# A change to a kernel

A Trainium2 kernel in Tile. Each change is traced through the code before it is run; then its result is given, and at the end why.

## The inputs

From the reference program:

~~~python
D_MODEL = 1024
BATCH = 1
SEQ = 512
DEPTH = 2
HEAD_DIM = 64
ATT_HEADS = 6
CONV_GROUPS = 4
RWKV_HEADS = 6
ATT_W = ATT_HEADS * HEAD_DIM
CONV_W = CONV_GROUPS * HEAD_DIM
RWKV_W = RWKV_HEADS * HEAD_DIM
D_MIX = ATT_W + CONV_W + RWKV_W
DIFF_HALF = HEAD_DIM // 2
CONV_K = 3
DECAY_LORA = 64
ICLR_LORA = 64
GATE_LORA = 128
RWKV_SPLITS = (RWKV_W, RWKV_W, RWKV_W, DECAY_LORA, ICLR_LORA, GATE_LORA)
RWKV_COLS = 3 * RWKV_W + DECAY_LORA + ICLR_LORA + GATE_LORA
N_IN = 3 * ATT_W + 3 * CONV_W + RWKV_COLS
D_FF = 4 * D_MODEL
Q_BLOCK = 128
NORM_EPS = 1e-6
GN_EPS = 64e-5
kernel_name = 'hymba_diffattn_shortconv_rwkv7'
_drawn_inputs = setup_inputs
def setup_inputs(seed: int = 0) -> dict:
    key = jax.random.key(seed)
    ks = iter(jax.random.split(key, 32))
    f32 = jnp.float32
    nrm = lambda shape, scale: jax.random.normal(next(ks), shape, f32) * scale
    uni = lambda shape: jax.random.uniform(next(ks), shape, f32)
    L = DEPTH
    return {
        'x': nrm((BATCH, SEQ, D_MODEL), 1.0),
        'norm_mix_g': 1.0 + nrm((L, D_MODEL), 0.02),
        'w_in': nrm((L, D_MODEL, N_IN), D_MODEL ** -0.5),
        'lam_q1': nrm((L, DIFF_HALF), 0.1),
        'lam_k1': nrm((L, DIFF_HALF), 0.1),
        'lam_q2': nrm((L, DIFF_HALF), 0.1),
        'lam_k2': nrm((L, DIFF_HALF), 0.1),
        'subln_g': 1.0 + nrm((L, HEAD_DIM), 0.02),
        'conv_w': nrm((L, CONV_K, CONV_W), CONV_K ** -0.5),
        'shift_mu': uni((L, RWKV_COLS)),
        'rwkv_w0': -6.0 + 5.0 * uni((L, RWKV_W)),
        'rwkv_w_up': nrm((L, DECAY_LORA, RWKV_W), 0.1 * DECAY_LORA ** -0.5),
        'rwkv_a0': nrm((L, RWKV_W), 0.1),
        'rwkv_a_up': nrm((L, ICLR_LORA, RWKV_W), 0.5 * ICLR_LORA ** -0.5),
        'rwkv_g_up': nrm((L, GATE_LORA, RWKV_W), GATE_LORA ** -0.5),
        'rwkv_k_k': 0.85 + nrm((L, RWKV_W), 0.02),
        'rwkv_k_a': 1.0 + nrm((L, RWKV_W), 0.02),
        'rwkv_r_k': nrm((L, RWKV_HEADS, HEAD_DIM), 0.1),
        'lnx_g': 1.0 + nrm((L, RWKV_W), 0.02),
        'lnx_b': nrm((L, RWKV_W), 0.02),
        'w_out': nrm((L, D_MIX, D_MODEL), D_MIX ** -0.5),
        'norm_mlp_g': 1.0 + nrm((L, D_MODEL), 0.02),
        'w_mlp_up': nrm((L, D_MODEL, D_FF), D_MODEL ** -0.5),
        'w_mlp_down': nrm((L, D_FF, D_MODEL), D_FF ** -0.5),
        'final_norm_g': 1.0 + nrm((D_MODEL,), 0.02),
    }
def setup_inputs(seed=0):
    import zlib
    import numpy as np
    out = dict(_drawn_inputs(seed))
    spreads = {}
    factors = {'lam_q1': 4.0,
     'subln_g': 4.887,
     'rwkv_w_up': 8.0,
     'rwkv_a0': 3.852,
     'rwkv_k_k': 5.642,
     'rwkv_k_a': 6.025,
     'lnx_g': 8.0,
     'lnx_b': 7.828,
     'final_norm_g': 2.87}
    for name, (base, spread) in spreads.items():
        noise = np.random.default_rng([zlib.crc32(name.encode()), seed]).standard_normal(out[name].shape)
        drawn = base * np.exp(spread * noise) if base else spread * noise
        out[name] = __import__('jax').numpy.asarray(drawn.astype(out[name].dtype))
    for name, factor in factors.items():
        out[name] = (out[name] * factor).astype(out[name].dtype)
    return out
~~~

## The kernel

This version passes the check below. Parts that the changes do not touch are left out, as marked.

~~~python
import math
from contextlib import ExitStack
import numpy as np
import concourse.bass as bass
import concourse.tile as tile
from concourse import mybir
from concourse._compat import with_exitstack
F32 = mybir.dt.float32
F32R = mybir.dt.float32r
BF16 = mybir.dt.bfloat16
I32 = mybir.dt.int32
U8 = mybir.dt.uint8
AF = mybir.ActivationFunctionType
ALU = mybir.AluOpType
AX = mybir.AxisListType
PSUM = bass.MemoryType.PSUM
L = 2
D = 1024
S = 512
P = 128
NK = D // P
NB = S // P
C = 64
NCH = S // C
HD = 64
ATT_H = 6
EPS = 1e-6
GN_EPS = 64e-5
DECAY = math.exp(-0.5)
N_KG = 4
NG_IN = 26
NG_OUT = 8
NG_UP = 32
NG_DN = 32
K_ORD = (0, 5, 3, 1, 6, 4, 2, 7)
OUT_CUT = (4, 8)
PLAN = ((24, 18, 15, 0, 3, 21, 6, 25, 1, 19, 16, 4, 22, 7, 20, 17, 2, 5, 11, 13, 8, 12, 9, 14, 23, 10),
        (24, 18, 25, 15, 0, 6, 3, 21, 19, 1, 16, 11, 4, 7, 22, 2, 20, 17, 5, 9, 13, 12, 8, 23, 14, 10))
HEAD = (24, 18, 15)
MIX = 3
NUP = 3
SIDE = ("xyxyyyxyyxxyyxxxyyyxxxyyyyxxy",
        "xxxxxyxxyyyyyxyxxyyyyyyxyxyyy")
SIDED = [("f", i) for i in range(1, NK)] + [(k, t) for k in "kbcpne" for t in range(3)] + [(k, i) for k in "zy" for i in range(2)]
OWN = (0, 5)
LO = ("xxxxxxyxyxyyyxxxyyyyyxyxxyyyyyyyxxxxyyyyxyyyyxxyxxxyyyyyyyyyyxxxxyyxxxxxxy",
      "xyxyyxxxyyxxyyxyxxyxyyxyyyyyyxxxyyyxyxyyyyyyyxxxxxyyyyyyyyyyxyxyxxxxyyxxyy")
ORDER = (
# ... lines 49 to 55 left out
         "B m A2 r A S B m B A2 S B r4 m2 B m2 A2 r2 S B2 S2 m r B r2 w m2 B R2 S4 R m3 y A d m S m3 A R S2 A2 R A2 R5 m5 R3 w A3 R2 m3 A y R2 A2 m3 "
         "A R2 A2 R m3 R2 m3 d w y R3 m R2 d S R m4 S m2 S R2 m4 S2 B w y d S5 B m3 B s3 m4 A S R m5 S2 w R A S2 B y A m4 s3 R m S d A m2 B2 A m5 B3 "
         "s2 B2 w S4 s T2 s x S s S s m3 B T d B m s B2 T m4 s B m3 s2 S m3 B2 w S m2 s x m B2 m2 S2 B4 m d s B m5 B w T B m3 s S2 m B2 s2 T2 m4 B2 s "
         "m x d B T m2 B3 s2 w m2 T s m2 x m B s B m2 S T B T s T d S m3 B m2 B s B s2 T w C s2 m4 s B C3 T2 B3 m s3 m5 s B2 m C B y m3 R w y s m3 B2 "
         "m2 R3 d2 B T2 S3 s m3 B S T2 m s3 w s m3 B2 S y S R2 C2 B2 C2 m4 s2 d s C T2 C m2 R B C2 S2 B3 s T m C m2 s5 m4 B3 w B s C B y C s4 m3 B m "
         "d B2 m4 B2 s5 B w B2 m2 S m B3 m2 U S2 m4 S B x d B3 m3 B S B S3 w m B m2 B3 m2 B m S4 m3 B2 m4 B S2 w S B m2 S2 B3 y2 S B3 m S d2 m3 B S "
         "U2 m3 S2 m3 U B S3 B2 w S T B S3 B S T m2 T2 m3 B3 S B T B y T B2 d T2 t T2 m5 B m2 C t w m3 t T m2 y C B T C S T2 d m4 S m t3 T4 m3 w m B "
# ... lines 63 to 80 left out
         "C3 m s2 B S m2 B s2 B m B2 S s w S2 s2 B2 m2 s m T s m s B2 m T2 m4 s2 m y d B m3 w B3 T m4 x B3 d m4 B5 m3 s m3 w m2 s2 m T s2 m5 y B m w "
         "y m3 d2 m3 B2 T2 s T3 s5 B m2 B s3 B T10 s B m3 s4 m2 T m s2 C2 m s3 C T B m2 B4 C w y S C2 B2 S m4 C m2 C B2 S2 d C2 B4 C B m2 w y S2 B2 S "
         "B2 m3 B2 S m d B m3 S3 B S m3 w B S3 m3 B S y S m B2 m S3 d B m B4 m2 B S m S m3 T B S2 B2 S B w B2 m2 y d S m S B T2 m B2 m3 B m3 B m3 T2 "
         "S B3 S2 B T w y B T U d T3 B t U2 B3 t T3 m5 t m2 B3 U2 B S T m5 T3 t3 w B S2 m T m2 T x d T2 m4 T t2 m3 t2 m3 w t V m2 t2 m2 x m2 t2 m2 d "
# ... lines 85 to 91 left out
SLOTS = (
# ... lines 93 to 164 left out
NG = NG_IN + NG_OUT + NG_UP + NG_DN
N_ONE = 4
WHOLE = 5
PT = 1
N_TWO = (NG_UP - N_ONE) // 2
MID = tuple(range(N_ONE)) + tuple(N_ONE + i + N_TWO * j for i in range(N_TWO) for j in range(2))
C_GMIX, C_GMLP, C_SUB, C_CONV, C_MU = 0, 8, 16, 17, 23
C_A0, C_KK, C_KA, C_RK, C_LG, C_LB = 34, 37, 40, 43, 46, 49
C_W0 = 52
N_PRM = 55
K_ID, K_RUN, K_GM, K_LV = 0, 128, 256, 384
K_M16 = K_LV + C
K_BO2 = K_M16 + C
N_CST = K_BO2 + 2
K_CENT, K_BONE = N_CST, N_CST + P
K_CAUS = N_CST + 2 * P
# ... lines 181 to 199 left out
def drive(work, order):
    for run in order.split():
        for _ in range(int(run[1:] or 1)):
            if next(work[run[0]], True) is None:
                raise RuntimeError("a step before what it needs: " + run)
    left = dict(work)
    while left:
        for k in list(left):
            if next(left[k], left) is left:
                del left[k]
class Pool:
    turn, base, table = {}, {}, {}
    def __init__(self, pool, name):
        self.pool, self.name = pool, name
    def tile(self, shape, dtype, tag, name, bufs=1):
        if bufs > 1 and SLOTS[0]:
            key = self.name + "/" + tag
            left = self.table.get(key)
            i = (self.base.get(key, 0) + left.pop() if left else self.turn.get(key, 0)) % bufs
            self.turn[key] = i + 1
            tag, bufs = f"{tag}.{i}", 1
        return self.pool.tile(shape, dtype, tag=tag, bufs=bufs, name=name)
    @classmethod
    def begin(cls, l):
        cls.base = {k: v for k, v in cls.turn.items() if k[:2] != "mp"}
        w = SLOTS[l].split()
        cls.table = {(k if k[:2] != "mp" else f"mp{l}" + k[2:]): [int(c) for c in reversed(v)] for k, v in zip(w[::2], w[1::2])}
    @classmethod
    def end(cls):
        if any(cls.table.values()):
            raise RuntimeError("tiles missing")
        cls.table = {}
@with_exitstack
def tile_trunk(ctx: ExitStack, tc: tile.TileContext, xT, wts, prm_d, cst_d, lora_d, gup_d, lam_d, fin_d, out):
    nc = tc.nc
    act, dve, pool = nc.scalar, nc.vector, nc.gpsimd
    def side(l, k, t):
        return dve if SIDE[l][SIDED.index((k, t))] == "x" else pool
    class Tensor:
        prev = None
        def matmul(self, *a, **k):
            ins = nc.tensor.matmul(*a, **k)
            self.prev = ins.ins
            return ins
        def transpose(self, *a, **k):
            ins = nc.tensor.transpose(*a, **k)
            self.prev = ins.ins
            return ins
    pe = Tensor()
    Pool.turn, Pool.table = {}, {}
    cp = Pool(ctx.enter_context(tc.tile_pool(name="cp", bufs=1)), "cp")
    wp = Pool(ctx.enter_context(tc.tile_pool(name="wp", bufs=2)), "wp")
    ps = Pool(ctx.enter_context(tc.tile_pool(name="ps", bufs=2, space=PSUM)), "ps")
    dp = Pool(ctx.enter_context(tc.tile_pool(name="dp", bufs=2, space=bass.MemoryType.DRAM)), "dp")
    def psum(tag, bufs, name):
        return ps.tile([P, 512], F32, tag=tag, bufs=bufs, name=name)
    prm = [cp.tile([P, N_PRM], F32, tag=f"prm{l}", name=f"prm{l}") for l in range(L)]
    nc.scalar.dma_start(prm[0], prm_d[0])
    x = [cp.tile([P, S], F32, tag=f"x{j}", name=f"x{j}") for j in range(NK)]
    xv = xT.rearrange("(j p) s -> j p s", p=P)
    cst = cp.tile([P, N_CST], F32, tag="cst", name="cst")
    fin = cp.tile([P, NK], F32, tag="fin", name="fin")
    caus = cp.tile([P, S], F32, tag="caus", name="caus")
    ident = cst[:, K_ID:K_ID + P]
    runs = cst[:, K_RUN:K_RUN + P].bitcast(U8)
    exact = cp.tile([P, 2, P], F32R, tag="exact", name="exact")
# ... lines 266 to 268 left out
    fixed = cp.tile([P, 9], F32, tag="ones1", name="ones1")
    ones1, mhalf, gn_eps = [fixed[:, i:i + 1] for i in range(3)]
    dve.memset(ones1, 1.0)
    pool.memset(mhalf, -0.5)
    pool.memset(gn_eps, GN_EPS)
    rr0 = cp.tile([P, NB], F32, tag="rr", bufs=2, name="rr0")
    WB = 3
    lean = [False]
    spare, turn = [None], [0]
    def weights(g, k0=0, k1=NK, home=None):
        for a in range(k0, k1, 4):
            n = min(4, k1 - a)
            turn[0] += 1
            if home is None and spare[0] and turn[0] % (WB + 1) == 0:
                pool_, tags, bufs = spare[0], ("raw4", "whi4", "wlo4"), 1
            else:
                pool_, tags, bufs = wp, ("raw", "whi", "wlo"), WB
            raw = pool_.tile([P, 4, P], F32, tag=tags[0], bufs=bufs, name=f"raw{g}_{a}")
            nc.sync.dma_start(raw[:, :n].rearrange("p k c -> p (k c)"), wts[g, :, a * P:(a + n) * P])
            if home is None:
                hi, lo = [pool_.tile([P, 4, P], F32R, tag=t, bufs=bufs, name=f"w{p}{g}_{a}") for p, t in zip(("hi", "lo"), tags[1:])]
            else:
                hi, lo = home(a)
            act.copy(hi[:, :n], raw[:, :n])
            (pool if a and lean[0] else dve).tensor_tensor(lo[:, :n], raw[:, :n], hi[:, :n].bitcast(F32), ALU.subtract)
            for k in range(n):
                yield hi[:, k], lo[:, k]
    def mm3_steps(out_ps, w, acts, n=NK):
        for k, ((whi, wlo), (ahi, alo)) in enumerate(zip(w, acts)):
            pe.matmul(out_ps, whi, ahi, start=(k == 0), stop=False)
            pe.matmul(out_ps, whi, alo, start=False, stop=False)
            pe.matmul(out_ps, wlo, ahi, start=False, stop=(k == n - 1))
            if k % 2 and k < n - 1:
                yield
    def mm3(out_ps, w, acts, n=NK):
        for _ in mm3_steps(out_ps, w, acts, n):
            pass
    def root_steps(y, x, n, add=None):
        if add is None:
            xx = cp.tile([P, 48], F32, tag="rsx", bufs=3, name="rsx")[:, :n]
            yield dve.tensor_scalar(xx, x, 1.0 / D, EPS, ALU.mult, ALU.add)
        else:
            xx = cp.tile([P, 48], F32, tag="rsx", bufs=3, name="rsx")[:, :n]
            yield pool.tensor_tensor(xx, x, add, ALU.add)
        yield pool.tensor_tensor(y, xx, mhalf.to_broadcast([P, n]), ALU.pow)
    nrm = {}
    def norm_tile(j, key):
        if j == 0:
            acc = wp.tile([P, S], F32, tag="acc", bufs=1, name=f"acc{key}")
            nrm[key] = [acc]
            act.activation(acc, x[j], AF.Square)
        else:
            sq = wp.tile([P, S], F32, tag="sq", bufs=2, name=f"sq{key}_{j}")
            act.activation(sq, x[j], AF.Square)
            dve.tensor_tensor(nrm[key][0], nrm[key][0], sq, ALU.add)
    def scaled(j, gcol, key):
        hi = cp.tile([P, S], F32R, tag=f"ahi{j}", name=f"ahi{key}_{j}")
        lo = cp.tile([P, S], F32R, tag=f"alo{j}", name=f"alo{key}_{j}")
        act.activation(hi, x[j], AF.Identity, scale=gcol)
        dve.scalar_tensor_tensor(lo, x[j], gcol, hi.bitcast(F32), ALU.mult, ALU.subtract)
        return hi, lo
    zero = wp.tile([P, S], BF16, tag="sq", bufs=2, name="zero")
    dve.memset(zero, 0.0)
    idle = psum("at", 2, "idle")
    for _ in range(10):
        pe.matmul(idle, zero[:, :P], zero, start=True, stop=True)
    acts = {}
    drv = [cp.tile([P, 16], F32, tag=f"drv{l}", name=f"drv{l}") for l in range(L)]
    nlam = cp.tile([P, L], F32, tag="nlam", name="nlam")
    def got(d, k):
        while k not in d:
            yield
        return d[k]
    LATE = 2
    def entry(ready, l):
        for j in range(NK - LATE if l else 0, NK):
            yield from got(ready, ("x", j))
            gcol = prm[l][:, C_GMIX + j:C_GMIX + j + 1]
            hi = cp.tile([P, S], F32R, tag=f"ahi{j}", name=f"ahim{l}_{j}")
            lo = cp.tile([P, S], F32R, tag=f"alo{j}", name=f"alom{l}_{j}")
            acts[j] = (hi, lo)
            yield act.activation(hi, x[j], AF.Identity, scale=gcol)
            yield dve.scalar_tensor_tensor(lo, x[j], gcol, hi.bitcast(F32), ALU.mult, ALU.subtract)
    def entry_norm(ready, l):
        for j in range(NK - LATE if l else 0, NK):
            yield from got(ready, ("x", j))
            if j == 0:
                acc = wp.tile([P, S], F32, tag="acc", bufs=1, name="accm0")
                nrm["m0"] = [acc]
                yield act.activation(acc, x[0], AF.Square)
            else:
                acc = nrm[f"m{l}"][0]
                sq = wp.tile([P, S], F32, tag="sq", bufs=2, name=f"sqm{l}_{j}")
# ... lines 362 to 365 left out
    def constants(ready):
# ... lines 367 to 380 left out
        lsum = cp.tile([P, 12], F32, tag="lsum", name="lsum")[:, :2 * L].rearrange("p (a b) -> p a b", b=2)
        yield dve.tensor_reduce(lsum, lpr, AX.X, ALU.add)
        lexp = cp.tile([P, L, 2], F32, tag="lexp", name="lexp")
        yield act.activation(lexp.rearrange("p a b -> p (a b)"), lsum.rearrange("p a b -> p (a b)"), AF.Exp)
        for l in range(L):
            li = 0.8 - 0.6 * math.exp(-0.3 * l)
            yield dve.tensor_tensor(nlam[:, l:l + 1], lexp[:, l, 1:2], lexp[:, l, 0:1], ALU.subtract)
            if l == L - 1:
                ready["nlam"] = True
            yield dve.tensor_scalar(nlam[:, l:l + 1], nlam[:, l:l + 1], 1.0, -li, ALU.mult, ALU.add)
    ov = out.rearrange("(j p) s -> j p s", p=P)
    def last_group(fp, wbase, mids):
        g, H = N_KG - 1, S // 2
        mine = mids[8 * g:8 * g + 8]
        acc = wp.tile([P, S], F32, tag="acc", bufs=1, name="accF")
        act.activation(cp.tile([P, NB], F32, tag="rr", bufs=2, name="rrF")[:, :1], ones1, AF.Sqrt)
        def group(j, home=None):
            return weights(wbase + NG_IN + NG_OUT + NG_UP + 8 * g + j, home=home)
        def evac(j, pt, q):
            w = q.stop - q.start
            dve.tensor_tensor(x[j][:, q], pt[:, :w], x[j][:, q], ALU.add)
            sq = acc if j == 0 else wp.tile([P, S], F32, tag="sq", bufs=2, name=f"sqF{q.start}_{j}")[:, q]
            act.activation(sq, x[j][:, q], AF.Square)
            if 0 < j < NK - 1:
                dve.tensor_tensor(acc[:, q], acc[:, q], sq, ALU.add)
            act.activation(x[j][:, q], x[j][:, q], AF.Identity, scale=fin[:, j:j + 1])
            return sq
        eps = cp.tile([P, 12], F32, tag="lsum", name="epsF")[:, :1]
        dve.memset(eps, EPS)
        eye = fp.tile([P, 4, P], F32R, tag="s1", name="eyeF")[:, 0]
        act.copy(eye, ident)
        def norm(half, sq):
# ... lines 413 to 418 left out
            yy, xt = [cp.tile([P, n], F32, tag=k, bufs=b, name=f"{k}F{half}") for k, b, n in (("rr", 2, NB), ("rsx", 3, 48))]
            yy, xx, t = yy[:, :2], xt[:, :2], xt[:, 24:26]
            hi, lo = [fp.tile([P, 4, P], F32R, tag=k, name=f"r{p}F{half}")[:, 0, :2] for p, k in (("hi", "s2"), ("lo", "s3"))]
# ... lines 422 to 436 left out
            rbs = fp.tile([P, H], F32, tag="c0", bufs=2, name=f"rbs{half}")
            act.copy(rbs, rb[-1][:, :H])
            os_ = []
            for j in range(NK):
                o = fp.tile([P, H], F32, tag=("p1", "p5", "u2", "c1")[j // 2], bufs=2, name=f"o{half}_{j}")
# ... lines 442 to 464 left out
        for j in range(WHOLE, NK):
            both = [fp.tile([P, NK, P], F32R, tag=f"t{p}{j - WHOLE}", name=f"f{p}{j}") for p in ("hi", "lo")]
# ... lines 467 to 480 left out
    for l in range(L):
# ... lines 482 to 486 left out
        with ExitStack() as mx:
            mx.enter_context(tc.manual_schedule())
            mp = Pool(mx.enter_context(tc.tile_pool(name=f"mp{l}", bufs=1)), f"mp{l}")
# ... lines 490 to 498 left out
            ad = mp.tile([P, NCH, P], F32, tag="ad", name=f"ad{l}")
            def tmp(name, tag="tp", bufs=6):
                return mp.tile([P, S], F32, tag=tag, bufs=bufs, name=f"{name}_{l}")
# ... lines 502 to 510 left out
            def piece(g, k):
                a = OUT_CUT[0] if k >= OUT_CUT[0] and NG_IN <= g < NG_IN + NG_OUT else k // 4 * 4
                return g, a, int(k > 0) if g in head and a == 0 else 0
            parts = {g: [mp.tile([P, NK, P], F32R, tag=t, bufs=n, name=f"w{s}{g}_s") for s, t, n in zip(("hi", "lo"), tt, nn_)]
                     for g, tt, nn_ in zip(head, (("qs", "ks"), ("ar", "ab"), ("bq", "kq"), ("qs", "ks")), ((2, 2), (1, 1), (1, 1), (2, 2)))}
            def loads():
# ... lines 517 to 524 left out
                for kind, *o in order:
                    if kind == "w":
                        g, a, _, k0, k1 = o
                        if k0 == 0:
                            whole[g, a] = wp.tile([P, 4, P], F32, tag="raw", bufs=WB, name=f"raw{wbase + g}_{a}")
# ... lines 530 to 538 left out
                    else:
                        if l == 0:
                            yield nc.sync.dma_start(cst, cst_d[:, :N_CST])
                            lamr = mp.tile([P, L, 2, 2, 32], F32, tag="nb", name="lamr")
# ... lines 543 to 548 left out
                            ex = wp.tile([P, 2, P], F32, tag="sq", bufs=2, name="ex")
# ... lines 550 to 553 left out
                        lor = mp.tile([P, 2, 384], F32, tag="bk", name=f"lor{l}")
                        ready["lor"] = lor
                        yield nc.sync.dma_start(lor, lora_d[l])
                        gup = mp.tile([P, 384], F32, tag="nn", name=f"gup{l}")
                        ready["gup"] = gup
                        yield nc.sync.dma_start(gup, gup_d[l])
            def wtile(g, a, s):
                if g in parts:
                    return parts[g][s][:, a:a + 4]
                t = ("hi", "lo")[s]
                return wp.tile([P, 4, P], F32R, tag="w" + t, bufs=WB, name=f"w{t}{wbase + g}_{a}")
            def casts():
                whole = {}
                for g, a, _, k0, k1 in pieces:
                    raw = yield from got(raws, (g, a, k0))
                    if k0 == 0:
                        whole[g, a] = wtile(g, a, 0)
                    hi = his[g, a, k0] = whole[g, a]
                    yield act.copy(hi[:, k0:k1], raw[:, k0:k1])
            def rests(which):
                whole = {}
                for i, (g, a, n, k0, k1) in enumerate(pieces):
                    eng = dve if g in head or LO[l][i - len(first)] == "x" else pool
                    if eng is which:
                        raw = yield from got(raws, (g, a, k0))
                        hi = yield from got(his, (g, a, k0))
                        if k0 == 0:
                            whole[g, a] = wtile(g, a, 1)
                        lo = los[g, a, k0] = whole[g, a]
                        yield eng.tensor_tensor(lo[:, k0:k1], raw[:, k0:k1], hi[:, k0:k1].bitcast(F32), ALU.subtract)
            def passes(out_ps, g, k, operand, first, last):
                at = piece(g, k)
                whi = (yield from got(his, at))[:, k - at[1]]
                ahi, alo = operand
                yield pe.matmul(out_ps, whi, ahi, start=first, stop=False)
                yield pe.matmul(out_ps, whi, alo, start=False, stop=False)
                wlo = (yield from got(los, at))[:, k - at[1]]
                if last:
                    pjs[(g, k) if NG_IN <= g < NG_IN + NG_OUT else g] = out_ps
                yield pe.matmul(out_ps, wlo, ahi, start=False, stop=last)
# ... lines 594 to 615 left out
            def outputs():
                for k0, k1, j in cuts:
                    pt = yield from got(pjs, (NG_IN + j, k1 - 1))
                    if k1 == NK:
                        ready["mixed", j] = True
                    yield dve.tensor_tensor(x[j], pt, x[j], ALU.add)
            def squares():
                for j in range(NK):
                    yield from got(ready, ("mixed", j))
                    yield from norm_steps_of(j, f"f{l}")
            def inputs():
                for j in range(NK):
                    yield from got(ready, ("mixed", j))
                    gcol = pr[:, C_GMLP + j:C_GMLP + j + 1]
                    hi = cp.tile([P, S], F32R, tag=f"ahi{j}", name=f"ahif{l}_{j}")
                    lo = cp.tile([P, S], F32R, tag=f"alo{j}", name=f"alof{l}_{j}")
                    inner[j] = (hi, lo)
                    yield act.activation(hi, x[j], AF.Identity, scale=gcol)
                    yield dve.scalar_tensor_tensor(lo, x[j], gcol, hi.bitcast(F32), ALU.mult, ALU.subtract)
            def norm_steps_of(j, key):
                if j == 0:
                    acc = wp.tile([P, S], F32, tag="acc", bufs=1, name=f"acc{key}")
                    nrm[key] = [acc]
                    yield act.activation(acc, x[j], AF.Square)
                else:
                    sq = wp.tile([P, S], F32, tag="sq", bufs=2, name=f"sq{key}_{j}")
                    yield act.activation(sq, x[j], AF.Square)
                    if j == NK - 1:
                        nrm["all" + key] = True
                    yield side(l, "f", j).tensor_tensor(nrm[key][0], nrm[key][0], sq, ALU.add)
            def inner_norm():
# ... lines 647 to 652 left out
                r = cp.tile([P, NB], F32, tag="rr", bufs=2, name=f"rr{key}")
# ... lines 654 to 658 left out
                rs = cp.tile([P, S], F32, tag="rs", bufs=1, name=f"rs{key}")
                nrm["rs"] = rs
                yield act.copy(rs, rb)
            def norm():
# ... lines 663 to 669 left out
                r = cp.tile([P, NB], F32, tag="rr", bufs=2, name=f"rr{key}")
# ... lines 671 to 676 left out
                rs = cp.tile([P, S], F32, tag="rs", bufs=1, name=f"rs{key}")
                ready["rs"] = rs
                yield act.copy(rs, rb)
            def shifted(g, n, out, name):
                pt = yield from got(pjs, g)
                rs = yield from got(ready, "rs")
                p = mp.tile([P, S + 1], F32, tag="pe1", bufs=2, name=f"p{name}_{l}")
                yield dve.tensor_tensor(p[:, 1:], pt, rs, ALU.mult)
                yield pool.memset(p[:, 0:1], 0.0)
                d = tmp(f"d{name}")
                yield from got(ready, "drv")
                yield act.activation(d, p[:, 1:], AF.Identity, scale=dr[:, n:n + 1])
                yield dve.scalar_tensor_tensor(out, p[:, :S], pr[:, C_MU + n:C_MU + n + 1], d, ALU.mult, ALU.add)
            def rates():
# ... lines 691 to 696 left out
                r = lambda name: mp.tile([P, S], F32R, tag="tp", bufs=6, name=f"{name}{l}")
# ... lines 698 to 705 left out
                ww, wl, wa, wb = [mp.tile([P, 384], F32R, tag=t, name=f"l{t}{l}") for t in ("kt", "vt", "x16", "ee")]
# ... lines 707 to 711 left out
                for t in range(3):
# ... lines 713 to 716 left out
                    w = mp.tile([P, S], F32, tag="lw", bufs=3, name=f"lw{l}_{t}")
                    lw[t] = w
                    yield dve.tensor_tensor_scan(w, runs, pw, 0.0, ALU.mult, ALU.add)
                for t in range(3):
# ... lines 721 to 723 left out
                    a = mp.tile([P, S], F32, tag="av", bufs=3, name=f"av{l}_{t}")
                    av[t] = a
                    yield act.activation(a, pa, AF.Sigmoid, bias=pr[:, C_A0 + t:C_A0 + t + 1])
            def gate():
                raw = yield from got(ready, "gup")
                gup = [mp.tile([P, 384], F32R, tag="gu" + p, name=f"gu{p}{l}") for p in "hl"]
# ... lines 730 to 735 left out
                sgd = [mp.tile([P, S], F32R, tag="sg" + p, name=f"sg{p}{l}") for p in "hl"]
# ... lines 737 to 739 left out
            def mix_out(j, src):
                home, key = (mp, "own") if j in OWN else (cp, "a")
                hi = home.tile([P, S], F32R, tag=f"{key}hi{j}", name=f"mhi{l}_{j}")
                lo = home.tile([P, S], F32R, tag=f"{key}lo{j}", name=f"mlo{l}_{j}")
                mixed[j] = (hi, lo)
                yield act.copy(hi, src)
                yield dve.tensor_tensor(lo, src, hi.bitcast(F32), ALU.subtract)
            def head_stat(prod, key):
                pt = psum("rp", 4, f"phs{key}")
                for b in range(NB):
                    ins = pe.matmul(pt[:, 2 * b:2 * b + 2], prod[:, b * P:(b + 1) * P], bo2, start=True, stop=True)
                yield ins
                return pt[:, :2 * NB]
            HF = (slice(0, C), slice(C, P))
            c3 = lambda ap: ap.rearrange("p (c s) -> p c s", s=C)
            QUADS = [(b, h, q) for b in range(NB) for h, q in ((0, 0), (0, 1), (1, 1), (1, 0))]
            X = lambda h, q: HF[q ^ h]
            def across(out, pt):
                yield act.copy(out[:, :, 0], pt[:, :, 0])
                for q in range(2):
                    yield act.copy(out[HF[q], :, 1], pt[HF[1 - q], :, 1])
            m16 = cst[:, K_M16:K_M16 + C]
            B = 16
            def rwkv_pair(t):
# ... lines 764 to 771 left out
                r2 = cp.tile([P, 3 * NB], F32, tag="rk", bufs=2, name=f"rk{n}")
# ... lines 773 to 778 left out
                dx = mp.tile([P, NCH, C + 1], F32, tag="dx", name=f"dx{n}")
# ... lines 780 to 783 left out
                dc = mp.tile([P, NCH], F32, tag="dc", bufs=2, name=f"dc{n}")
# ... lines 785 to 794 left out
                ar = mp.tile([P, 2, NCH, C], F32, tag="ar", name=f"ar{n}")
                bk = mp.tile([P, 2, NCH, C], F32, tag="bk", name=f"bk{n}")
# ... lines 797 to 800 left out
                nn = mp.tile([P, 2 * NB, C], F32, tag="nn", name=f"nn{n}")
                bq = mp.tile([P, NB, 2, 2, C], F32, tag="bq", name=f"bq{n}")
                kq = mp.tile([P, NB, 2, 2, C], F32, tag="kq", name=f"kq{n}")
# ... lines 804 to 830 left out
                ab = mp.tile([P, NB, 2, 2, C], F32, tag="ab", name=f"ab{n}")
                kt = mp.tile([P, NB, P], F32, tag="kt", name=f"kt{n}")
                vt = mp.tile([P, NB, P], F32, tag="vt", name=f"vt{n}")
                b4 = lambda ap: ap.rearrange("p (b h s) -> p b h s", h=2, s=C)
                def turned(name, src):
                    pt = psum("rp", 4, f"{name}{n}")
                    for b in range(NB):
                        ins = pe.transpose(pt[:, b * P:(b + 1) * P], src(b), ident)
                    yield ins
                    return pt
# ... lines 841 to 850 left out
                phi = mp.tile([P, S], F32R, tag="ty", bufs=2, name=f"pd{n}hi")
                yield act.copy(phi, pd)
                plo = mp.tile([P, S], F32R, tag="ty", bufs=2, name=f"pd{n}lo")
# ... lines 854 to 860 left out
                bon = mp.tile([P, S], F32, tag="bon", name=f"bon{n}")
# ... lines 862 to 875 left out
                zw = mp.tile([P, 2 * NB, 2, C], F32, tag="bk", name=f"zw{n}")
# ... lines 877 to 900 left out
                db = mp.tile([P, NCH, C], F32, tag="rt", name=f"db{n}")
                ptq = mp.tile([P, NCH, C], F32, tag="yi", name=f"pt{n}")
# ... lines 903 to 913 left out
                st = mp.tile([P, NCH, C], F32, tag="nn", name=f"st{n}")
# ... lines 915 to 939 left out
                ysum = mp.tile([P, NB, 2, C], F32, tag="tp", bufs=6, name=f"ysum{n}")
# ... lines 941 to 949 left out
                st_ = cp.tile([P, 2 * NB], F32, tag="ys", bufs=2, name=f"ys{n}")
                yield dve.tensor_reduce(st_, ysq.rearrange("p (i f) -> p i f", f=HD), AX.X, ALU.add)
                ry = cp.tile([P, 2 * NB], F32, tag="ry", bufs=2, name=f"ry{n}")
# ... lines 953 to 966 left out
            def rwkv_inverse(t):
                n = f"{l}_{t}"
                nn = yield from got(ready, ("nn", t))
                nm = mp.tile([P, 2 * NB, C], F32, tag="ee", name=f"nm{n}")
                yield side(l, "n", t).tensor_tensor(nm, nn, m16.unsqueeze(1).to_broadcast([P, 2 * NB, C]), ALU.mult)
                nd = mp.tile([P, 2 * NB, B], F32, tag="nd", name=f"nd{n}")
                yield dve.tensor_reduce(nd, nm.rearrange("p c (i s) -> p c s i", s=B), AX.X, ALU.add)
                dn = dp.tile([NCH, P, B], F32, tag="dn", bufs=2, name=f"dn{n}")
                yield nc.sync.dma_start(dn.rearrange("c p s -> p c s"), nd)
                nb = mp.tile([C, B, B], F32, tag="nb", name=f"nb{n}")
                yield nc.sync.dma_start(nb, dn.rearrange("c (i r) s -> (c i) r s", r=B))
                xb = mp.tile([C, B, B], F32, tag="xb", name=f"xb{n}")
                yield pool.memset(xb, 0.0)
                yield pool.memset(xb.rearrange("p r s -> p (r s)")[:, 0::B + 1], 1.0)
                for k in range(B - 1, 0, -1):
                    m = B - k
                    tt = mp.tile([C, B * B // 4], F32, tag="tt", name=f"tt{n}_{k}")
                    t3 = tt[:, :k * m].rearrange("p (r s) -> p r s", s=m)
                    yield pool.tensor_tensor(t3, nb[:, :k, k:k + 1].to_broadcast([C, k, m]),
                                             xb[:, k:k + 1, k:].to_broadcast([C, k, m]), ALU.mult)
                    yield pool.tensor_tensor(xb[:, :k, k:], xb[:, :k, k:], t3, ALU.add)
                dm = dp.tile([NCH, P, B], F32, tag="dm", bufs=2, name=f"dm{n}")
                yield nc.sync.dma_start(dm.rearrange("c (i r) s -> (c i) r s", r=B), xb)
                xd = mp.tile([P, 2 * NB, B], F32, tag="nd", name=f"xd{n}")
                yield nc.sync.dma_start(xd, dm.rearrange("c p s -> p c s"))
                N8 = 2 * NB
                x16 = mp.tile([P, N8, C], F32, tag="x16", name=f"x16_{n}")
# ... lines 994 to 997 left out
                xs = mp.tile([P, NB, C], F32, tag="nb", name=f"xs{n}")
                for q in HF[::-1]:
                    o = HF[1] if q is HF[0] else HF[0]
                    yield dve.tensor_tensor(xs[o].rearrange("p c (i s) -> p c i s", s=B),
                                            xd[q, 1::2].unsqueeze(2).to_broadcast([C, NB, C // B, B]),
                                            m16[q].rearrange("p (i s) -> p i s", s=B).unsqueeze(1).to_broadcast([C, NB, C // B, B]),
                                            ALU.mult)
                flat = lambda ap: ap.rearrange("p c s -> p (c s)")
                by_head = lambda ap, h: ap.rearrange("p (b h) s -> p b h s", h=2)[:, :, h]
                b3 = lambda ap: ap[:, :NB * C].rearrange("p (b s) -> p b s", s=C)
                lv = cst[:, K_LV:K_LV + C].unsqueeze(1).to_broadcast([P, N8, C])
                ee = mp.tile([P, N8, C], F32, tag="ee", name=f"ee{n}")
                yield side(l, "e", t).tensor_tensor(ee, nn, lv, ALU.mult)
                yi = mp.tile([P, N8, C], F32, tag="yi", name=f"yi{n}")
# ... lines 1012 to 1017 left out
                rt = mp.tile([P, N8, C], F32, tag="rt", name=f"rt{n}")
# ... lines 1019 to 1028 left out
                yj = mp.tile([P, N8, C], F32, tag="yi", name=f"yj{n}")
                yield dve.transpose(flat(yj), flat(x16))
                H = C // 2
                UU = [(slice(q * C, q * C + H), slice(q * C + H, (q + 1) * C)) for q in range(2)]
# ... lines 1033 to 1040 left out
                rt2 = mp.tile([P, N8, H], F32, tag="rt", name=f"rt2{n}")
                h3 = lambda ap: ap[:, :NB * H].rearrange("p (b s) -> p b s", s=H)
                for h in range(2):
                    for q in range(2):
# ... lines 1045 to 1058 left out
            def conv(i):
                def part(g, name):
                    pt = yield from got(pjs, g)
                    rs = yield from got(ready, "rs")
                    r = tmp(f"{name}{i}", "tc", 2)
                    yield dve.tensor_tensor(r, pt, rs, ALU.mult)
                    return r
                cc = yield from part(11 + i, "cc")
                uu = yield from part(13 + i, "uu")
                z = mp.tile([P, S + 2], F32, tag="cz", bufs=1, name=f"cz{l}_{i}")
                yield pool.memset(z[:, 0:2], 0.0)
                yield side(l, "z", i).tensor_tensor(z[:, 2:], cc, uu, ALU.mult)
                bg = yield from part(9 + i, "bg")
                tap = lambda j: pr[:, C_CONV + 2 * j + i:C_CONV + 2 * j + i + 1]
                y0 = tmp(f"cy{i}", "mix", MIX)
                yield act.activation(y0, z[:, 0:S], AF.Identity, scale=tap(0))
# ... lines 1075 to 1078 left out
            def att_pair(t):
                n = f"{l}_{t}"
                qk = []
                for i, nm in enumerate("qk"):
# ... lines 1083 to 1089 left out
                    hi = mp.tile([P, S], F32R, tag="tq", bufs=2, name=f"{nm}hi{n}")
                    yield act.copy(hi, f)
                    lo = mp.tile([P, S], F32R, tag="tq", bufs=2, name=f"{nm}lo{n}")
                    yield dve.tensor_tensor(lo, f, hi.bitcast(F32), ALU.subtract)
                    ds = []
                    for src, part in ((hi, "hi"), (lo, "lo")):
                        d = dp.tile([2, 2, 32, S], F32, tag=f"d{nm}{part}", bufs=2, name=f"d{nm}{part}{n}")
# ... lines 1097 to 1099 left out
                def stacked(h):
                    r = []
                    for i, nm in enumerate("qk"):
                        f = mp.tile([96, 2, S], F32R, tag=f"{nm}s", bufs=2, name=f"{nm}s{n}_{h}")
                        for g, part in enumerate(((0, 0, 1), (0, 1, 0))[i]):
                            yield nc.sync.dma_start(f[32 * g:32 * g + 32].bitcast(F32), qk[i][part][h].rearrange("e p s -> p e s"))
                        r.append(f)
                    return r
# ... lines 1108 to 1111 left out
                v = mp.tile([P, NB, P], F32, tag="v", name=f"v{n}")
# ... lines 1113 to 1117 left out
                ot = mp.tile([P, NB, P], F32, tag="ot", name=f"ot{n}")
                oss = mp.tile([P, 2 * NB], F32, tag="oss", bufs=2, name=f"oss{n}")
                osq = mp.tile([P, HD], F32, tag="osq", name=f"osq{n}")
                s0q = mp.tile([P, 2 * NB], F32, tag="s0q", bufs=2, name=f"s0q{n}")
                for h in range(2):
# ... lines 1123 to 1126 left out
                    for b in range(NB):
                        nk = (b + 1) * P
                        sm = mp.tile([P, 4], F32, tag="sm4", bufs=4, name=f"sm{n}_{h}_{b}")
# ... lines 1130 to 1136 left out
                        for e in range(2):
                            p_ = mp.tile([P, S], F32, tag="pp", bufs=2, name=f"pp{n}_{h}_{b}_{e}")
                            mxx = mp.tile([P, 1], F32, tag="mx", bufs=4, name=f"mx{n}_{h}_{b}_{e}")
# ... lines 1140 to 1158 left out
                        if b == 0:
                            pT = mp.tile([P, NB * (NB + 1) // 2, P], F32, tag="pT", bufs=PT, name=f"pT{n}_{h}")
# ... lines 1161 to 1174 left out
                ro = cp.tile([P, 2 * NB], F32, tag="ro", bufs=2, name=f"ro{n}")
# ... lines 1176 to 1184 left out
                yield from mix_out(t, om)
            work = {"d": loads(), "w": casts(), "x": rests(dve), "y": rests(pool), "m": products(), "o": outputs(),
                    "n": norm(), "g": rates(), "h": gate(), "i": inputs(), "p": squares(), "N": inner_norm()}
            work |= {"e": entry(ready, l), "q": entry_norm(ready, l)}
# ... lines 1189 to 1201 left out
        with ExitStack() as mx:
            fp = mx.enter_context(tc.tile_pool(name=f"fp{l}", bufs=1))
            spare[0] = fp
            RING = 10
            H = S // 2
            mids = []
            rs = nrm["rs"]
            def kept(m):
                i = len(mids)
                hi = fp.tile([P, S], F32R, tag="mh", bufs=RING, name=f"mh{l}_{i}")
                lo = fp.tile([P, S], F32R, tag="ml", bufs=RING, name=f"ml{l}_{i}")
                act.copy(hi, m)
                pool.tensor_tensor(lo, m, hi.bitcast(F32), ALU.subtract)
                mids.append((hi, lo))
            def square(cs, name):
                r = fp.tile([P, S], F32, tag="r", bufs=2, name=f"r{name}")
                for i, c in enumerate(cs):
                    q = slice(i * H, i * H + c.shape[1])
                    dve.scalar_tensor_tensor(r[:, q], c, 0.0, rs[:, q], ALU.max, ALU.mult)
                m = fp.tile([P, S], F32, tag="m", bufs=3, name=f"m{name}")
                act.activation(m, r, AF.Square)
                kept(m)
            def up(i):
                if i < NUP:
                    pt = ups[i]
                else:
                    pt = psum("rp", 4, f"up{l}_{i}")
                    mm3(pt, weights(wbase + NG_IN + NG_OUT + i), acts)
                square([pt], f"{l}_{i}")
            bn, th = {}, {}
            none = cp.tile([P, NB], F32, tag="rr", bufs=2, name=f"none{l}")[:, :1]
            dve.tensor_scalar(none, rs[:, :1], 0.0, None, ALU.is_lt)
            def by_gain(j):
                if j == 0:
                    fp.tile([P, 8], F32, tag="pad0", name=f"pad0_{l}")
                bn[j] = fp.tile([P, 2, H], F32, tag="shi" if j < 4 else "slo", bufs=5, name=f"bn{l}_{j}")
                if j == 4:
                    fp.tile([P, 24], F32, tag="pad1", name=f"pad1_{l}")
                act.activation(bn[j].rearrange("p a s -> p (a s)"), x[j], AF.Identity, scale=pr[:, C_GMLP + j:C_GMLP + j + 1],
                               bias=none)
            def blocks(k):
                b1, b2 = bn[k], bn[k + 4]
                t = [fp.tile([P, 2, H], F32, tag=f"s{2 * (k % 2) + i + 1}", name=f"t{l}_{k}_{i}") for i in range(2)]
                dve.tensor_tensor(t[0][:, 0], b1[:, 1], b1[:, 0], ALU.subtract)
                dve.tensor_tensor(t[0][:, 1], b2[:, 1], t[0][:, 0], ALU.subtract)
                dve.tensor_tensor(t[1][:, 0], b2[:, 1], b1[:, 1], ALU.subtract)
                dve.tensor_tensor(t[1][:, 1], b2[:, 0], t[0][:, 1], ALU.subtract)
                hi, lo = th[k] = [fp.tile([P, 4, H], F32R, tag=f"t{p}{k}", name=f"t{p}{l}_{k}") for p in ("hi", "lo")]
                for i in range(2):
                    u = slice(2 * i, 2 * i + 2)
                    act.copy(hi[:, u], t[i])
                    pool.tensor_tensor(lo[:, u], t[i], hi[:, u].bitcast(F32), ALU.subtract)
            def two(i0, i1):
                n = f"{l}_{i0}"
                wg = wbase + NG_IN + NG_OUT
                def raw(i, a):
                    t = fp.tile([P, 4, P], F32, tag="sraw", bufs=6, name=f"raw{n}_{i}_{a}")
                    nc.sync.dma_start(t.rearrange("p k c -> p (k c)"), wts[wg + i, :, a * P:(a + 4) * P])
                    return t
                def both(src, name):
                    hi, lo = [fp.tile([P, 4, P], F32R, tag=f"s{p}", bufs=5, name=f"s{p}{n}_{name}") for p in ("hi", "lo")]
                    act.copy(hi, src)
                    dve.tensor_tensor(lo, src, hi.bitcast(F32), ALU.subtract)
                    return hi, lo
                def sum_(name, a, b, op):
                    t = fp.tile([P, 4, P], F32, tag=name, name=f"{name}{n}")
                    dve.tensor_tensor(t, a, b, op)
                    return t
                def small(name):
                    return fp.tile([P, H], F32, tag=name, bufs=2, name=f"{name}{n}")
                def product(pt, w, moving, first=True):
                    whi, wlo = w
                    for k in range(4):
                        ahi, alo = moving(k)
                        pe.matmul(pt, whi[:, k], ahi, start=(first and k == 0), stop=False, skip_group_check=True)
                        pe.matmul(pt, whi[:, k], alo, start=False, stop=False, skip_group_check=True)
                        pe.matmul(pt, wlo[:, k], ahi, start=False, stop=(k == 3), skip_group_check=True)
                blk = lambda d, q: lambda k: [p[:, q * H:(q + 1) * H] for p in acts[4 * d + k]]
                smm = lambda q: lambda k: [p[:, q] for p in th[k]]
                pa, pb = [psum("rp", 4, f"p{i}{n}")[:, :H] for i in "ab"]
                pc = psum("at", 2, f"pc{n}")[:, :H]
                c0 = fp.tile([P, S], F32, tag="c0", bufs=2, name=f"c0{n}")
                w11 = raw(i0, 0)
                product(pa, both(w11, "p1"), blk(0, 0))
                p1 = small("p1")
                act.copy(p1, pa)
                w21 = raw(i1, 0)
                w22 = raw(i1, 4)
                s1 = sum_("s1", w21, w22, ALU.add)
                product(pb, both(s1, "p5"), smm(0))
                p5 = small("p5")
                dve.tensor_copy(p5, pb)
                s2 = sum_("s2", s1, w11, ALU.subtract)
                product(pa, both(s2, "p6"), smm(1), False)
                u2 = small("u2")
                act.copy(u2, pa)
                w12 = raw(i0, 4)
                product(pc, both(w12, "p2"), blk(1, 0))
                dve.tensor_tensor(c0[:, :H], pc, p1, ALU.add)
                s3 = sum_("s3", w11, w21, ALU.subtract)
                product(pa, both(s3, "p7"), smm(2), False)
                c1 = small("c1")
                act.copy(c1, pa)
                dve.tensor_tensor(c1, c1, p5, ALU.add)
                s4 = sum_("s4", w12, s2, ALU.subtract)
                product(pb, both(s4, "p3"), blk(1, 1), False)
                dve.tensor_tensor(c0[:, H:], pb, u2, ALU.add)
                square([c0], f"{n}_0")
                product(pa, both(w22, "p4"), smm(3), False)
                square([pa, c1], f"{n}_1")
            def down(h, js):
                g, k0 = h // 2, 4 * (h % 2)
                for j in js:
                    pt = psum("mm", 2, f"dn{l}_{h}_{j}")
                    mm3(pt, weights(wbase + NG_IN + NG_OUT + NG_UP + 8 * g + j, k0, k0 + 4), mids[4 * h:4 * h + 4], 4)
                    dve.tensor_tensor(x[j], pt, x[j], ALU.add)
                    if h == 2 * N_KG - 1 and j < NK - LATE:
                        norm_tile(j, f"m{l + 1}")
            for i in range(N_ONE):
                up(i)
            for j in range(NK):
                by_gain(j)
            for k in range(4):
                down(0, (2 * k, 2 * k + 1))
                blocks(k)
            h, half = 1, 0
            for p in range(N_TWO):
                two(N_ONE + p, N_ONE + N_TWO + p)
                if len(mids) >= 4 * h + 6 and h < 2 * N_KG - 2 * (l == L - 1):
                    down(h, range(4 * half, 4 * half + 4))
                    h, half = h + half, 1 - half
            while h < 2 * N_KG - 2 * (l == L - 1):
                down(h, range(4 * half, 4 * half + 4))
                h, half = h + half, 1 - half
            if l == L - 1:
                last_group(fp, wbase, mids)
            spare[0] = None
        if l + 1 < L:
            acts = [scaled(j, prm[l + 1][:, C_GMIX + j:C_GMIX + j + 1], f"m{l + 1}") for j in range(NK - LATE)]
def _cols(v):
    return np.ascontiguousarray(v.reshape(-1, P).T)
def _layout(inputs):
    a = {k: np.asarray(v) for k, v in inputs.items()}
    xT = np.ascontiguousarray(a["x"].reshape(S, D).T)
    def groups(w):
        k, n = w.shape
        return w.reshape(k // P, P, n // P, P).transpose(2, 1, 0, 3)
# ... lines 1349 to 1361 left out
    for l in range(L):
        prm[l, :, C_GMIX:C_GMIX + 8] = _cols(a["norm_mix_g"][l])
        prm[l, :, C_GMLP:C_GMLP + 8] = _cols(a["norm_mlp_g"][l])
        prm[l, :, C_SUB] = np.tile(a["subln_g"][l], 2)
# ... lines 1366 to 1371 left out
        lora[l, :, 0] = np.tile(a["rwkv_w_up"][l], (2, 1))
        lora[l, :, 1] = np.tile(a["rwkv_a_up"][l], (2, 1))
# ... lines 1374 to 1385 left out
def kernel(**inputs):
    import concourse.bacc as _bacc
    from concourse.bass_utils import run_bass_kernel_spmd as _run
    arrays = _layout(inputs)
    nc = _bacc.Bacc("TRN2", target_bir_lowering=False, num_devices=1, dynamic_dma_scratch_size=1024)
    args = [nc.dram_tensor(n, a.shape, mybir.dt.from_np(a.dtype), kind="ExternalInput").ap() for n, a in arrays.items()]
    args.append(nc.dram_tensor("outT", (D, S), F32, kind="ExternalOutput").ap())
    with tile.TileContext(nc) as tc:
        tile_trunk(tc, *args)
    r = _run(nc, [arrays], core_ids=[0])
    got = r.results[0]["outT"]
    return np.ascontiguousarray(got.T).reshape(1, S, D)
~~~

## The check

Each version is built for the chip and then run in the instruction-level simulator with its race detector on. The run must end, and the outputs must be finite and agree with the reference within bounds. A version can fail by a data race, a semaphore race, a deadlock, NaN or inf, wrong values, a read of memory that it has not written, or a refusal by the build. The simulator fills memory that was never written with NaN and refuses most reads of bytes that still belong to an earlier tile. Tile gives a tile its slot at its first write; tiles of one tag take their slots in the order in which the code first writes them, while other ready work may be reordered; a deadlock over slots is found when the kernel is built. The race detector takes semaphore waits and drains, with what follows from them, as order. Queue order serves between TensorE's matmuls and transposes, except in the row-tile case below; on another engine it does not order a compute instruction's write after an earlier compute instruction's read, whatever the distance. It also counts as data races, when nothing orders them, two engines on one PSUM bank and 32-partition quadrant, reads included; two matmuls from different row tiles of one tiling mode into one bank and quadrant; and two Pool instructions in which different Q7 cores both read or both write the same 16 partitions, the cores being counted from each operand's start partition. A wait on an engine's compute instruction covers its earlier compute instructions. Most reads of SBUF or PSUM bytes last written under another tensor's name are refused, padding included.

## Change 1, to the kernel above

~~~diff
--- before.py
+++ after.py
@@ -163,7 +163,7 @@
          "wp/whi 01201201201201201201201201201201201201201201201201201201201201201201201201 "
          "wp/wlo 01201201201201202102102102102102102102102102102102102102102102102102102102 ")
 NG = NG_IN + NG_OUT + NG_UP + NG_DN
-N_ONE = 4
+N_ONE = 6
 WHOLE = 5
 PT = 1
 N_TWO = (NG_UP - N_ONE) // 2
@@ -1228,7 +1228,7 @@
                     pt = psum("rp", 4, f"up{l}_{i}")
                     mm3(pt, weights(wbase + NG_IN + NG_OUT + i), acts)
                 square([pt], f"{l}_{i}")
-            bn, th = {}, {}
+            bn, th, tb = {}, {}, {}
             none = cp.tile([P, NB], F32, tag="rr", bufs=2, name=f"none{l}")[:, :1]
             dve.tensor_scalar(none, rs[:, :1], 0.0, None, ALU.is_lt)
             def by_gain(j):
@@ -1239,18 +1239,24 @@
                     fp.tile([P, 24], F32, tag="pad1", name=f"pad1_{l}")
                 act.activation(bn[j].rearrange("p a s -> p (a s)"), x[j], AF.Identity, scale=pr[:, C_GMLP + j:C_GMLP + j + 1],
                                bias=none)
-            def blocks(k):
-                b1, b2 = bn[k], bn[k + 4]
-                t = [fp.tile([P, 2, H], F32, tag=f"s{2 * (k % 2) + i + 1}", name=f"t{l}_{k}_{i}") for i in range(2)]
-                dve.tensor_tensor(t[0][:, 0], b1[:, 1], b1[:, 0], ALU.subtract)
-                dve.tensor_tensor(t[0][:, 1], b2[:, 1], t[0][:, 0], ALU.subtract)
-                dve.tensor_tensor(t[1][:, 0], b2[:, 1], b1[:, 1], ALU.subtract)
-                dve.tensor_tensor(t[1][:, 1], b2[:, 0], t[0][:, 1], ALU.subtract)
-                hi, lo = th[k] = [fp.tile([P, 4, H], F32R, tag=f"t{p}{k}", name=f"t{p}{l}_{k}") for p in ("hi", "lo")]
+            def blocks(q):
+                hi, lo = th[q] = [fp.tile([P, 4, H], F32R, tag=f"t{p}{q}", name=f"t{p}{l}_{q}") for p in ("hi", "lo")]
                 for i in range(2):
                     u = slice(2 * i, 2 * i + 2)
-                    act.copy(hi[:, u], t[i])
-                    pool.tensor_tensor(lo[:, u], t[i], hi[:, u].bitcast(F32), ALU.subtract)
+                    t = fp.tile([P, 2, H], F32, tag=("s3", "s4")[i] if q % 2 == 0 else "c0", bufs=1 + q % 2, name=f"t{l}_{q}_{i}")
+                    for k in (2 * i, 2 * i + 1):
+                        b1, b2, o = bn[k], bn[k + 4], t[:, k % 2]
+                        if q == 0:
+                            dve.tensor_tensor(o, b1[:, 1], b1[:, 0], ALU.subtract)
+                        elif q == 1:
+                            dve.tensor_tensor(o, b2[:, 1], tb[0, i][:, k % 2], ALU.subtract)
+                        elif q == 2:
+                            dve.tensor_tensor(o, b2[:, 1], b1[:, 1], ALU.subtract)
+                        else:
+                            dve.tensor_tensor(o, b2[:, 0], tb[1, i][:, k % 2], ALU.subtract)
+                    tb[q, i] = t
+                    act.copy(hi[:, u], t)
+                    dve.tensor_tensor(lo[:, u], t, hi[:, u].bitcast(F32), ALU.subtract)
             def two(i0, i1):
                 n = f"{l}_{i0}"
                 wg = wbase + NG_IN + NG_OUT
@@ -1277,7 +1283,7 @@
                         pe.matmul(pt, whi[:, k], alo, start=False, stop=False, skip_group_check=True)
                         pe.matmul(pt, wlo[:, k], ahi, start=False, stop=(k == 3), skip_group_check=True)
                 blk = lambda d, q: lambda k: [p[:, q * H:(q + 1) * H] for p in acts[4 * d + k]]
-                smm = lambda q: lambda k: [p[:, q] for p in th[k]]
+                smm = lambda q: lambda k: [p[:, k] for p in th[q]]
                 pa, pb = [psum("rp", 4, f"p{i}{n}")[:, :H] for i in "ab"]
                 pc = psum("at", 2, f"pc{n}")[:, :H]
                 c0 = fp.tile([P, S], F32, tag="c0", bufs=2, name=f"c0{n}")
@@ -1321,9 +1327,9 @@
                 up(i)
             for j in range(NK):
                 by_gain(j)
-            for k in range(4):
-                down(0, (2 * k, 2 * k + 1))
-                blocks(k)
+            down(0, range(NK))
+            for q in range(4):
+                blocks(q)
             h, half = 1, 0
             for p in range(N_TWO):
                 two(N_ONE + p, N_ONE + N_TWO + p)
~~~

### Trace

1. The diff, hunk by hunk.
 - `N_ONE = 6` replaces 4. It touches `N_TWO`, `MID`, the loop `for i in range(N_ONE)`, the pairs in `two`, and the fill of the ring `mh`/`ml`.
 - `tb = {}` is a new dictionary of tiles.
 - `blocks(q)` replaces `blocks(k)`. `th[q]` stays [P,4,H] in tags `thi{q}`/`tlo{q}`. The temporaries are [P,2,H], in `s3`/`s4` (bufs 1) for even q and in `c0` (bufs 2) for odd q. The low parts move from `pool` to `dve`.
 - `smm` now indexes `th[q][:, k]`.
 - The driver runs `down(0, range(NK))` first, then the four `blocks(q)`.

2. Counts after `N_ONE = 6`. `N_TWO = (32 - 6) // 2 = 13`. `MID` is 0..5, then 6, 19, 7, 20, up to 18, 31, which is 32 entries. The driver calls `up(0)` to `up(5)` and then `two(6 + p, 19 + p)`. Each `two` appends group i0 (`square([c0])`) and then group i1 (`square([pa, c1])`), the same order as `MID`. The use of `MID` in `_layout` lies in left-out lines. The printed order and the printed tuple agree.

3. Do the single groups have their inputs? `up(0..2)` take `ups[i]`, because `NUP = 3`. `up(3..5)` take `psum("rp", 4, ...)` and `weights(...)` over k 0..7 with `acts`. Groups 4 and 5 simply repeat what group 3 already did, with operands of the same kinds.

4. Does the ring of 10 mids still turn? Six mids exist before `down(0)`. The first trip, p=0, gives 8 mids, below the 4*1+6 = 10 needed. p=1 gives 10 and runs the first half of `down(1)`. p=2 writes mids 10 and 11 into the slots of mids 0 and 1, last read by `down(0)`, and then runs the second half, so h=2. A middle trip, p=4, writes mids 14 and 15 over mids 4 and 5, whose readers in `down(1)` came at p=2. The last trip, p=12, reaches 32 mids. In layer 1 the `down` calls stop at h=6. Writing mid 31 needs mid 21, a reader of which is `down(5)`, completed in code order at 28 mids. The ring closes without trouble.

5. The arithmetic of `blocks`. The old code had t0 = b1[1]-b1[0], t1 = b2[1]-t0, t2 = b2[1]-b1[1] and t3 = b2[0]-t1. The new branches q=0, 1, 2, 3 give the same four, with `tb[0, i][:, k % 2]` and `tb[1, i][:, k % 2]` as the earlier sums. For i=0, k is 0 and 1; for i=1, k is 2 and 3. The slice `u = slice(2*i, 2*i+2)` places k at index k of `th[q]`, and `smm` reads `p[:, k]`. Values and shapes match: [P,H] moving operands, F32R, from SBUF.

6. Engine legality. Each difference is a VectorE instruction with two SBUF inputs on all 128 partitions, so the start quadrants are equal. `dve.tensor_tensor(lo[:, u], t, hi[:, u].bitcast(F32), ...)` has [P,2,H] shapes throughout. Moving it off GpSimd adds no PSUM access.

7. Space in `fp`. `s3`, `s4` and `c0` already exist at 4*P*4 = 2048 bytes per slot, and [P,2,H] in fp32 is 2*256*4 = 2048 bytes. `s1` and `s2` remain through `two`. `c0` already had bufs 2. No tag grows, so no space sum is needed.

8. The slots of `bn`. `shi` has five slots, four of them held by `bn[0..3]`, and `slo` is the same for `bn[4..7]`. The sixth `both` tile needs `bn[0]` released, whose last reader is in `blocks(3)` (nothing after that reads it). That holds provided `blocks` itself can finish.

9. Can the temporaries get their slots? `fp` is entered as a plain `tc.tile_pool`, so the `Pool` wrapper's renaming of tags does not apply, and `bufs=1 + q % 2` is 1 for even q and 2 for odd q. By hand:
 - q=0: t(0,0) in `s3`, t(0,1) in `s4`.
 - q=1, i=0: t(1,0) takes the first slot of `c0`; its writes read `tb[0, 0]`.
 - q=1, i=1: t(1,1) takes the second slot of `c0`; its writes read `tb[0, 1]`.
 - q=2, i=0: t(2,0) needs `s3`. Readers of t(0,0) are its `act.copy`, its `lo` subtract and the q=1 subtracts. None of them writes or reads t(2,0), so it is released. `s4` for t(2,1) goes the same way.
 - q=3, i=0: t(3,0) asks for a third tile of `c0`, with two slots.

10. Is either `c0` slot free at q=3, i=0? The first write of t(3,0) is `dve.tensor_tensor(o, b2[:, 0], tb[1, i][:, k % 2], ALU.subtract)` with i=0, k=0. Its second input is `tb[1, 0]`, which is t(1,0), the holder of the first slot. t(1,0) is released only after all its accessors, and this instruction is one of them, as is the k=1 subtract that follows. So the instruction waits for a slot that can be released only after it has run.

11. Could the other slot serve? It holds t(1,1), whose readers include the q=3, i=1 subtracts that write t(3,1). t(3,1) is a later tile of `c0` and is first written after t(3,0) in code order. Even if the i=1 work were tried first, its first write reads t(1,1) and would find both slots held by t(1,0) and t(1,1). No reordering of ready work frees either one. Four tiles with cross-generation reads need at least a third slot. The cycle is closed.

12. Was the old form safe here? In it `t[1][:, 1]` read `t[0][:, 1]` with both tiles in different tags, and a tag was reused only at k+2, where nothing read the older tile. The alternation of the new code protects q=1 against q=0 and q=2 against q=1, but q=3 reads q=1, which has the same parity and the same tag.

13. The remaining places. Moving `down(0, range(NK))` ahead keeps `psum("mm", 2)` and `weights` as they were. The left-out lines of `last_group` also use `fp` tags, but they come after the cycle. `Pool.begin` tables do not cover `fp`. The new order of first tile() calls can shift addresses inside `fp`; Tile tracks these, and no printed line depends on them.

14. Weighing. The indices, the ring, the arithmetic and the space all hold. The one fault is the third `c0` tile in `blocks(3)`, first met in layer 0, and it is certain on every schedule, since the write of t(3,0) itself reads a holder of the slot. The forecast is that the build finds a deadlock over slots of tag `c0` before anything is simulated.

Verdict before the run: it deadlocks (chance of passing: 3 in 100).

### Result

The version deadlocked.

~~~text
DeadlockException: Deadlock detected!
Tile t0_3_0_4527 (needed by I-4528, InstTensorTensor from kernel.py::1256) is waiting for a slot of tag 'c0' of pool 'fp0' (bufs=2); all of that tag's slots are held by t0_1_0_4503, t0_1_1_4508.
Tile raw74_0_5338 (needed by I-5339, InstDMACopy from kernel.py::287) is waiting for a slot of tag 'raw.0' of pool 'wp' (bufs=1); all of that tag's slots are held by raw70_4_5098.
Tile whi70_4_5100 (needed by I-5102, InstTensorCopy from kernel.py::292) is waiting for a slot of tag 'whi.1' of pool 'wp' (bufs=1); all of that tag's slots are held by whi66_4_4860.
Tile raw75_0_5358 (needed by I-5359, InstDMACopy from kernel.py::287) is waiting for a slot of tag 'raw4' of pool 'fp0' (bufs=1); all of that tag's slots are held by raw71_4_5118.
Tile whi71_4_5120 (needed by I-5122, InstTensorCopy from kernel.py::292) is waiting for a slot of tag 'whi4' of pool 'fp0' (bufs=1); all of that tag's slots are held by whi67_4_4880.
Tile raw76_0_5378 (needed by I-5379, InstDMACopy from kernel.py::287) is waiting for a slot of tag 'raw.1' of pool 'wp' (bufs=1); all of that tag's slots are held by raw72_4_5138.
Tile whi72_4_5140 (needed by I-5142, InstTensorCopy from kernel.py::292) is waiting for a slot of tag 'whi.2' of pool 'wp' (bufs=1); all of that tag's slots are held by whi68_4_4900.
Tile raw77_0_5398 (needed by I-5399, InstDMACopy from kernel.py::287) is waiting for a slot of tag 'raw.2' of pool 'wp' (bufs=1); all of that tag's slots are held by raw73_4_5158.
Tile whi73_4_5160 (needed by I-5162, InstTensorCopy from kernel.py::292) is waiting for a slot of tag 'whi.0' of pool 'wp' (bufs=1); all of that tag's slots are held by whi69_4_4920.
Tile dn0_1_2_4897 (needed by I-4904, InstMatmult from kernel.py::241) is waiting for a slot of tag 'mm.1' of pool 'ps' (bufs=1); all of that tag's slots are held by dn0_1_0_4857.
[cut]
~~~

## Trying a fix

Steps 9 to 11 found this fault. Tile t0_3_0, needed by line 1256, waits for `c0` in `fp0` (bufs=2), held by t0_1_0 and t0_1_1, whose q=3 readers come later. The `raw`, `whi` and `mm.1` waits follow; the message is cut. Generation 3 needs tags that generation 1 does not hold: `s1`, `s2`.

~~~diff
--- before.py
+++ after.py
@@ -1244,5 +1244,5 @@
                 for i in range(2):
                     u = slice(2 * i, 2 * i + 2)
-                    t = fp.tile([P, 2, H], F32, tag=("s3", "s4")[i] if q % 2 == 0 else "c0", bufs=1 + q % 2, name=f"t{l}_{q}_{i}")
+                    t = fp.tile([P, 2, H], F32, tag=(("s3", "s4"), ("c0", "c0"), ("s3", "s4"), ("s1", "s2"))[q][i], bufs=2 if q == 1 else 1, name=f"t{l}_{q}_{i}")
                     for k in (2 * i, 2 * i + 1):
                         b1, b2, o = bn[k], bn[k + 4], t[:, k % 2]
~~~

The q=3 tiles are the first in `s1` and `s2`, so their writes wait for no slot and the `c0` tiles are released after them. Both tags already exist at 2048 bytes with one slot for `sum_`, so space does not grow. The first `sum_` tiles wait only for copies and subtracts already in code. The remaining risk is a fault after `blocks` that the deadlock hid, likely only in left-out lines of `last_group` or in shifted addresses. Chance of passing: 87 in 100.

The patched version passed the check.

The run confirms the cause and that `s1` and `s2` break the cycle; the patched version was not run on a chip. The patch cures the fault for the check and keeps the whole change. It gives up some freedom: the first `s1` and `s2` tiles of `two` wait for readers of the q=3 tiles. `s3` and `s4` would serve too, once the q=2 tiles are read. The forecast's doubt about `last_group` was a guess at left-out lines.

## Why change 1 failed

A tile takes its slot at its first write and gives it back after its last accessor. So an instruction that first writes one tile of a tag while it reads another needs a free slot beside the one it reads. The first half comes from Tile's stated slot behaviour, and the failed build bears out the whole. The second slot of `c0` was no help: `t0_1_1`, which holds it, is still to be read by the subtracts that write t(3,1), a later tile of the same tag.

Before the change, a difference that read another temporary found it in a different tag of the same `blocks(k)`, and nothing read a tile from an earlier call.

On a chip. The build stops while the instructions are being ordered, so no program exists and nothing reaches a chip.

On a chip. The build stops while the instructions are being ordered, so no program exists and nothing reaches a chip.

The trace in hindsight. The forecast was right, and steps 9 to 11 decided it.

Step 8 is false twice. "The sixth `both` tile needs `bn[0]` released": with five slots and four held, it is the second `both` tile that needs one of the five released, not necessarily that of `bn[0]`. "whose last reader is in `blocks(3)`": `bn[0]` is only ever `b1`, last read at q=2; q=3 reads `b2`, that is `bn[4..7]`.

Step 4 is false in "whose readers in `down(1)` came at p=2": half of them came at p=1, with 10 mids, and half at p=2.

The pass of the patched version bears out what the trace found of the ring, the new driver order and the arithmetic. The use of `MID` in `_layout` rested on left-out lines.

To carry over. When temporaries are moved between slot tags, list for each new tile the older tiles of its tag that the instruction that first writes it reads, and those with an accessor that can run only after that instruction. Together they must be fewer than `bufs`.
